# A change to a kernel

A Trainium2 kernel in raw Bass. Each change is traced through the code before it is run; then its result is given, and at the end why.

## The inputs

From the reference program:

~~~python
D_MODEL = 2048
BATCH = 1
SEQ = 256
DEPTH = 1
EPS = 1e-6
N_BRANCH = 3
BRANCH_WIDTH = D_MODEL // 4
SGU_GROUPS = 8
SGU_GROUP_DIM = BRANCH_WIDTH // SGU_GROUPS
SGU_CHUNK = 128
MOBA_HEADS = 8
MOBA_HEAD_DIM = BRANCH_WIDTH // MOBA_HEADS
MOBA_BLOCK = 256
MOBA_TOPK = 3
MOBA_QBLOCK = 64
POOL_WINDOWS = (2, 4, 8, 16)
POOL_GROUPS = 4
POOL_GROUP_DIM = BRANCH_WIDTH // POOL_GROUPS
IN_SPLIT_POINTS = tuple(BRANCH_WIDTH * i for i in range(1, 7))
IN_WIDTH = 6 * BRANCH_WIDTH + N_BRANCH * D_MODEL
D_FF = 11 * D_MODEL // 4
CONV_WIDTH = 3
N_MOD = 6
_first_inputs = first_inputs
_narrow_inputs = first_inputs
N_META = 16
MLA_HEADS = 16
Q_LORA = 512
KV_LORA = 512
QK_NOPE = 128
QK_ROPE = 64
V_HEAD = 128
ROPE_THETA = 10000.0
Q_BLOCK = 128
SSM_WIDTH = 1024
SSM_GROUP = 16
SSM_GROUPS = SSM_WIDTH // SSM_GROUP
SSM_STATE = 64
DT_MIN = 1e-3
DT_MAX = 1e-1
N_BRANCH_2 = 2
D_FF_2 = -(-8 * D_MODEL // (3 * 256)) * 256
OFF_Q = Q_LORA
OFF_KV = OFF_Q + KV_LORA
def setup_inputs(seed=0):
    out = dict(first_inputs(seed))
    for name, value in second_inputs(seed + 1).items():
        if name != "x":
            out[name + "_2"] = value
    return out
def setup_inputs(seed=0):
    import zlib
    import numpy as np
    out = dict(_drawn_inputs(seed))
    spreads = {}
    factors = {'meta_tokens_2': 8.0,
     'norm_mix_2': 8.0,
     'w_in_2': 4.114,
     'norm_q_2': 8.0,
     'w_q_up_2': 8.0,
     'norm_kv_2': 8.0,
     'w_kv_up_2': 7.282,
     'w_attn_proj_2': 7.275,
     'ssm_lambda_re_2': 64.0,
     'ssm_lambda_im_2': 64.0,
     'ssm_log_step_2': 64.0,
     'ssm_b_re_2': 64.0,
     'ssm_b_im_2': 64.0,
     'ssm_c_re_2': 64.0,
     'ssm_c_im_2': 64.0,
     'ssm_d_2': 5.05,
     'w_glu_val_2': 4.436,
     'w_glu_gate_2': 8.0,
     'w_out_2': 3.797,
     'norm_ffn_2': 64.0,
     'norm_final_2': 7.662}
    for name, (base, spread) in spreads.items():
        noise = np.random.default_rng([zlib.crc32(name.encode()), seed]).standard_normal(out[name].shape)
        drawn = base * np.exp(spread * noise) if base else spread * noise
        out[name] = __import__('jax').numpy.asarray(drawn.astype(out[name].dtype))
    for name, factor in factors.items():
        out[name] = (out[name] * factor).astype(out[name].dtype)
    return out
~~~

## The kernel

This version passes the check below. Parts that the changes do not touch are left out, as marked.

~~~python
from contextlib import ExitStack, contextmanager
import numpy as np
import concourse.bass as bass
from concourse import mybir
F32 = mybir.dt.float32
F32R = mybir.dt.float32r
ALU = mybir.AluOpType
ACT = mybir.ActivationFunctionType
AX = mybir.AxisListType
P = 128
D = 2048
KD = D // P
S = 256
# ... lines 14 to 19 stand in the diff
NMOD = 6
FF = 5632
KF = FF // P
FC = FF // 256
EPS = 1e-6
HEADS1, DH1 = 8, 64
HEADS2, NOPE, ROPE = 16, 128, 64
SCALE1 = DH1 ** -0.5
SCALE2 = (NOPE + ROPE) ** -0.5
LAT = 512
SSM = 1024
KS = SSM // P
NST = 32
CH4 = 4
NCH = L // CH4
MCH = META // CH4
OCH = S // CH4
NB4 = 4
NA4 = NCH // NB4
NEG = -1.0e30
TWO_PI = float(2 * np.pi)
CH_OUT1 = 18 + 12
CH_DOWN1 = 18 + 12 + 4 + FC
SSQ_LAT = 4
CH_DOWN2 = CH_DOWN1 + 4 + 4 + 8 + 4 + 8 + 4 + FC
CH_OUT2 = CH_DOWN2 - FC - 4
R_OUT1, R_META, R_DOWN1, NORMS_X3 = 3, 5, 6, 10
BRANCH = 6
V_, U_, Z_, Q_, K_, VA_ = range(BRANCH)
ROUNDS1 = ["mod0", "ws0", "ws1", "mod1", "sgu0", "sgu1", "mod2", "qk0", "p0", "p1", "mod3", "p2", "p3", "qk1",
           "p4", "mod4", "p5", "p6", "p7", "qk2", "mod5", "p8", "p9", "p10", "p11", "qk3", "mod6",
           "p12", "p13", "p14", "mod7", "p15", "mod_rows1", "mod8"]
R1 = {n: 8 + i for i, n in enumerate(ROUNDS1)}
R_MERGE = 8 + len(ROUNDS1)
CH_GATES2 = 18 + 12 + 4 + FC + 4 + 4
DOWN_TILES = [4] * 8 + [3] * 4
G_IN1, G_MERGE, G_OUT1, G_UP, G_DOWN = 72, 12, 16, 88, 48
G_IN2, G_HEADS, G_PROJ, G_GLU, G_OUT2 = 48, 16, 16, 16, 16
N_GROUPS = G_IN1 + G_MERGE + G_OUT1 + G_UP + G_DOWN + G_IN2 + G_HEADS + G_PROJ + G_GLU + G_OUT2 + G_UP + G_DOWN
G_BEFORE_HEADS = G_IN1 + G_MERGE + G_OUT1 + G_UP + G_DOWN + G_IN2
N_FRONT = 2 * D // C * (KD // GK)
A_IN, A_OUT, A_UP = 36, 12, 16
class Tally:
    def __init__(self):
        self.base, self.k, self.i, self.per = 0, 0, None, 0
    @property
    def n(self):
        if self.i is None:
            return self.base + self.k
        return self.i * self.per + (self.base + self.k)
    @property
    def slot(self):
        return self.base + self.k
    def on_bank(self, b):
        if self.i is None:
            return (self.base + self.k + 1 - b) // 2
        return self.i * (self.per // 2) + (self.base + self.k + 1 - b) // 2
    def early(self, n):
        return self.i is None and self.base + self.k < n
    def add(self, n=1):
        self.k += n
@contextmanager
def engine_loop(eng, times, *tallies):
    with eng.Fori(0, times) as i:
        for t, per in tallies:
            t.base, t.k, t.i, t.per = t.base + t.k, 0, i, per
        yield i
        for t, per in tallies:
            assert t.k == per, [(a.k, b) for a, b in tallies]
    for t, per in tallies:
        t.base, t.k, t.i = t.base + per * times, 0, None
class Chain:
    def __init__(self, eng, sem):
        self.eng, self.sem, self.t = eng, sem, Tally()
    def __call__(self, ins):
        ins.then_inc(self.sem, 1)
        self.t.add()
        self.eng.wait_ge(self.sem, self.t.n)
def block_program(nc, a, out):
    with ExitStack() as ctx:
        base = (nc.sbuf_base + 255) // 256 * 256
        K = 1024
        def at(name, shape, kb, dt=F32):
            size = int(np.prod(shape[1:])) * 4
            assert base + kb * K + size <= nc.sbuf_usable_end, (name, kb)
            return nc.alloc_sbuf_tensor_at(name, shape, dt, offset=base + int(kb * K))
        sems = {}
        def sem(name):
            if name not in sems:
                sems[name] = ctx.enter_context(nc.semaphore(name))
            return sems[name]
        raw = at("w_raw", [P, 4, GK, C], 0)
        whi = at("w_hi", [P, 4, GK, C], 32, F32R)
        wlo = at("w_lo", [P, 4, GK, C], 0, F32R)
        x = at("x_res", [P, TT, D], 64)
        pos = [80.0]
        def small(name, shape, dt=F32):
            t = at(name, shape, pos[0], dt)
            pos[0] += (int(np.prod(shape[1:])) * 4 + 31) // 32 * 32 / K
            return t
        ident = small("ident", [P, P])
        brow = small("bias_rows", [P, 2, C])
        wconv = small("conv_taps", [P, FC, 4, 4])
        mcol = small("mod_cols", [P, (NMOD - 2) * D // P])
        ones = small("ones", [P, 1])
        cond = small("cond", [P, KD])
        ssq = small("sumsq", [P, 8])
        rstd = small("rstd", [P, 8])
        mhalf = small("minus_half", [P, 8])
        sgub = small("sgu_b", [P, 8])
        pscale = small("pool_scale", [P, 4])
        nmax = small("neg_max", [P, 4])
        rsum = small("row_sum", [P, 4])
        rinv = small("row_inv", [P, 4])
        ssmd = small("ssm_d", [P, KS])
        B64 = 64 / K
        U = 86.75
        assert pos[0] <= U - 2 * B64, pos
        def u(name, shape, kb, dt=F32):
            return at(name, shape, U + kb, dt)
        ada1 = [u(f"ada1_{j}", [P, GK, C], 104 + 8 * j) for j in range(2)]
        macc1 = [u(f"mod_sum1_{j}", [P, C], 96 + 2 * j) for j in range(2)]
        ada2 = [u(f"ada2_{j}", [P, GK, C], 16 + 8 * j) for j in range(2)]
        macc2 = [u(f"mod_sum2_{j}", [P, C], 48 + 2 * j) for j in range(3)]
        ada3 = [u("ada3_0", [P, GK, C], 68), u("ada3_1", [P, GK, C], 112)]
        macc3 = [u("mod_sum3_0", [P, C], 66), u("mod_sum3_1", [P, C], 110)]
        modr3 = u("mod_rows3", [D // P, P], 75.5)
        X0 = 64 - U
        h1T = [u("h1T_hi", [P, KD, S], 0, F32R), u("h1T_lo", [P, KD, S], 16, F32R)]
        pg = u("proj", [P, BRANCH, TT, C], 32)
        gs1 = [u(f"gates_out{j}", [P, TT, C], 56 + 4 * j) for j in range(2)]
        gb1 = [u(f"gates_in{j}", [P, TT, C], 32 + 4 * j) for j in range(3)]
        h1 = u("h1", [P, TT, D], 56)
        tril = u("tril", [P, P], 88)
        row1, rowT1 = u("row1", [P, 2, D], 32), u("rowT1", [P, D], 48)
        y3T = [u("y3T_hi", [P, 3, 4, S], 64, F32R), u("y3T_lo", [P, 3, 4, S], 76, F32R)]
        wsn = u("sgu_w", [P, 8, P], 56)
        wsT = u("sgu_wT", [P, 8, P], 60)
        yp = u("pool_y", [P, 4, S], 88)
        sgug = u("sgu_g", [P, BW], 92)
        dist = u("alibi_dist", [P, TT, S], 94)
        qkT = u("qkT", [P, 2, 4, P], 100)
        poolm = u("pool_m", [P, 4, TT, S], X0)
        poolw = u("pool_w", [P, 4, P], X0 + 8)
        pooledT = u("pooledT", [P, 4, S], X0 + 10)
        sc1 = u("scores1", [P, 2, S], X0 + 14)
        pT1 = u("probsT1", [P, 2, S], X0 + 10)
        merged = u("merged", [P, TT, D], 0)
        mgT = [u("mgT_hi", [P, KD, S], 88, F32R), u("mgT_lo", [P, KD, S], 104, F32R)]
        mtmp = u("merge_tmp", [P, TT, C], 44)
        y1 = u("y1", [P, TT, D], 56)
        rowA2, rowB2 = u("rowA2", [P, D], 0), u("rowB2", [P, D], 8)
        scol2 = u("scale_cols2", [P, 2, KD], 72)
        sums1 = u("sums1", [P, TT, 4], 72.25)
        modt2 = u("mod_tmp2", [P, 2, S], 74)
        h2T = [u("h2T_hi", [P, KD, S], -B64, F32R), u("h2T_lo", [P, KD, S], 16 - B64, F32R)]
        hid = [u("hid_hi", [P, KF, S], 32, F32R), u("hid_lo", [P, KF, S], 76, F32R)]
        y2 = u("y2", [P, TT, D], 0)
# ... lines 178 to 185 stand in the diff
        krw = u("kr_w", [P, KD, ROPE], 80)
        krwh = u("kr_w_hi", [P, KD, ROPE], 84, F32R)
        krwl = u("kr_w_lo", [P, KD, ROPE], 88, F32R)
# ... lines 189 to 199 stand in the diff
        Pt = u("phase_p", [P, 2, NST, NA4], X0 + 8)
        Qt = u("phase_q", [P, 2, NST, NB4], X0 + 12.25)
        scol = u("ssm_cols", [P, 12, NST], X0 + 13.25)
        lpow = u("lam_pow", [P, 2, NST, 5], 22.875)
        braw = u("ssm_b", [P, 2, NST, 16], 0)
        btmp = u("ssm_bt", [P, 2, NST, 16], 4)
        ptmp = u("phase_tmp2", [P, 2, NST, 8], 24.125)
        ys = u("ys", [P, NST, OCH], 0)
        U2 = u("u_steps", [P, NST, NCH], 8)
        W4 = [u(f"turn_{j}", [P, 2, 4, NCH], 16.5 + 2.125 * j) for j in range(2)]
        mgt = [u(f"decay_{j}", [P, 4, NCH], 20.75 + 1.0625 * j) for j in range(2)]
        vv = u("ssm_v", [P, 2, 4, NCH], 24.125)
        zz = u("ssm_z", [P, 2, 4, NCH], 26.25)
        xx = u("ssm_x", [P, 2, 4, OCH], 28.375)
        c5 = [u(f"c_pow{j}", [P, 2, 4, 5 * 32], 74.25 + 5 * j) for j in range(2)]
        bsrc = u("b_pow", [P, 2, 4, CH4 * 32], 84.25)
        bpT = u("b_powT", [P, 2, 4, P], 88.25)
# ... lines 217 to 223 stand in the diff
        attf = u("att_cols", [P, KD, S], 32)
        qnT = [u("qnT0", [P, 2, S], 48), u("qnT1", [P, 2, S], 66)]
        qrt = u("q_rope_tmp", [P, S], 50)
        qrT = [u("qrT0", [P, S], 51), u("qrT1", [P, S], 68)]
        knT = [u("knT0", [P, 2, L], 52), u("knT1", [P, 2, L], 69)]
# ... lines 229 to 235 stand in the diff
        mxT = [u("mxT_hi", [P, KD, S], 66, F32R), u("mxT_lo", [P, KD, S], 82, F32R)]
        fin = u("fin", [P, TT, D], 0)
        rowF = u("rowF", [P, D], 16)
        acc = [ctx.enter_context(nc.psum_tensor(f"acc{i}", [P, 2, C], F32)) for i in range(2)]
        tp = [ctx.enter_context(nc.psum_tensor(f"tp{i}", [P, C], F32)) for i in range(2)]
        ms = [ctx.enter_context(nc.psum_tensor(f"ms{i}", [P, C], F32)) for i in range(2)]
        block = ctx.enter_context(nc.Block())
        raw_in = [sem(f"raw_in{i}") for i in range(4)]
        ada_used, hi_made, lo_made, pe_used = sem("ada_used"), sem("hi_made"), sem("lo_made"), sem("pe_used")
        ada_in = [sem("ada_in0"), sem("ada_in1")]
        mod_used, mod_acc, mod_sum = sem("mod_used"), sem("mod_acc"), sem("mod_sum")
        acc_free = sem("acc_free")
        g1_saved = [sem("g1_saved0"), sem("g1_saved1")]
        tp_full, tp_hi = sem("tp_full"), sem("tp_hi")
        tp_free = [sem("tp_free0"), sem("tp_free1")]
        vt = brow[:].rearrange("p a b -> p (a b)")[:, 0:8 * NCH].rearrange("p (r q c) -> p r q c", r=2, q=4)
        sqj = brow[:, 0]
        gcol, gmix = mcol[:, 0:KD], mcol[:, KD:2 * KD]
        wflat = wconv[:].rearrange("p a b c -> p (a b c)")
        metaT = wflat[:, 0:KD * META].rearrange("p (k s) -> p k s", s=META)
        sums2 = wflat[:, 256:264].rearrange("p (t c) -> p t c", c=4)
        rrow = wconv[:].rearrange("p a b c -> p (a b c)")[:, 0:S]
        modr1 = wconv[0:2 * D // P].rearrange("p a b c -> p (a b c)")[:, 0:P]
        zc = brow[:].rearrange("p a b -> p (a b)").rearrange("p (f s) -> p f s", f=4)
        def cols(t, n, w=C):
            return t[:, :, n * w:(n + 1) * w]
        def bank(n):
            return acc[n % 2]
        @block.sync
        def _(sp):
            def load(slot, src):
                sp.dma_start(raw[:, slot].rearrange("p k c -> p (k c)"), src).then_inc(raw_in[slot], 16)
            def row(t, g):
                return t[bass.ds(g, 1)].rearrange("g p n -> (g p) n")
            for j in range(4):
                load(j, a["ada_stream"][j])
            with sp.Fori(1, N_FRONT // 4) as i:
                for j in range(4):
                    sp.wait_ge(ada_used, (i - 1) * 4 + j + 1)
                    load(j, row(a["ada_stream"], i * 4 + j))
            for j in range(4):
                sp.wait_ge(ada_used, N_FRONT - 3 + j)
                load(j, a["w_stream"][j])
            def load_ada(dst, slot, src):
                sp.dma_start(dst[slot][:].rearrange("p k c -> p (k c)"), src).then_inc(ada_in[slot], 16)
            for j in range(2):
                load_ada(ada1, j, a["ada_stream"][N_FRONT + j])
            for s in range(G_IN1):
                sp.wait_ge(pe_used, s + 1)
                load(s % 4, a["w_stream"][s + 4])
                r = s // 2 - 1
                if s % 2 == 0 and s and r + 2 < A_IN:
                    sp.wait_ge(mod_used, r + 1)
                    load_ada(ada1, r % 2, a["ada_stream"][N_FRONT + r + 2])
                n = s // 4 - BRANCH - 1
                if s % 4 == 3 and n >= 0:
                    sp.wait_ge(sem("g1_act"), n + 1)
                    sp.dma_start(a["g1_dram"][n], gs1[n % 2][:]).then_inc(g1_saved[n % 2], 16)
            for s in range(G_MERGE):
                sp.wait_ge(pe_used, G_IN1 + s + 1)
                load(s % 4, a["w_stream"][G_IN1 + s + 4])
                if s == 3:
                    n = 4 * 3 - 1
                    sp.wait_ge(sem("g1_act"), n + 1)
                    sp.dma_start(a["g1_dram"][n], gs1[n % 2][:]).then_inc(g1_saved[n % 2], 16)
            for j in range(2):
                load_ada(ada2, j, a["ada_stream"][N_FRONT + A_IN + j])
            for s in range(G_OUT1):
                g_ = G_IN1 + G_MERGE + s
                sp.wait_ge(pe_used, g_ + 1)
                load(s % 4, a["w_stream"][g_ + 4])
                if s + 2 < A_OUT:
                    sp.wait_ge(mod_used, A_IN + s + 1)
                    load_ada(ada2, s % 2, a["ada_stream"][N_FRONT + A_IN + s + 2])
            def stream(g0, g1):
                with sp.Fori(0, (g1 - g0) // 4) as i:
                    for j in range(4):
                        sp.wait_ge(pe_used, i * 4 + (g0 + j + 1))
                        load(j, row(a["w_stream"], i * 4 + (g0 + j + 4)))
            def one(g_):
# ... lines 316 to 343 left out
            for n in range(8):
# ... lines 345 to 347 left out
                sp.dma_start(a["g_dram"][n], gst[n % 2][:]).then_inc(sem("g_saved"), 16)
# ... lines 349 to 384 left out
        def _(pool):
            chain = Chain(pool, sem("pool_chain"))
# ... lines 387 to 413 left out
            def bias_row(n):
                fetch(f"brow{n % 2}", brow[:, n % 2], bc(a["b_in"][0, n * C:(n + 1) * C]))
# ... lines 416 to 521 left out
            rsqrt_mean(LAT, [(P, 0, 2)])
            rsqrt_mean(LAT, [(P, 3, 5), (META, 5, 6)])
            fetch("mask2", mask2[:], a["mask2"])
# ... lines 525 to 529 left out
            fetch("eyek", eyek[:], a["eyek"])
            for r in range(2):
                fetch("ropeT", ropeT[r][:], a["rope_cols"][:, r])
# ... lines 533 to 668 left out
        def _(act):
            chain = Chain(act, sem("act_chain"))
# ... lines 671 to 697 left out
            turns_hi(h1T[0], KD)
# ... lines 699 to 732 left out
            for r in range(2):
                copy_round(R1[f"ws{r}"], wsT[:, 4 * r:4 * r + 4].rearrange("p a b -> p (a b)"), C)
# ... lines 735 to 804 left out
            def hi_mod(n):
                for k in range(2 * n, 2 * n + 2):
                    act.wait_ge(tp_full, rounds.n + 1)
                    for q in range(2):
                        kk = 2 * k + q
                        ins = sc.activation(h2T[0][:, kk], tp[rounds.slot % 2][:, q * S:(q + 1) * S], ACT.Identity,
                                            scale=scol2[:, 0, kk:kk + 1], bias=mcol[:, KD + kk:KD + kk + 1])
# ... lines 812 to 878 left out
            for n in range(4):
                for q in range(12):
                    if n and q == 2:
                        down_squares(n - 1)
                    if n == 1 and q == 4:
                        act.wait_ge(sem("ld_rows4"), 48)
                        for c in range(4):
                            ins = sc.activation(sqj[:META], nmeta[:, c * C:(c + 1) * C], ACT.Square, accum_out=rsum[:META, c:c + 1])
# ... lines 887 to 894 left out
            sc.activation(nT[0][:, :, 0:META], metaT, ACT.Copy).then_inc(sem("in2_hi"), 1)
# ... lines 896 to 898 left out
            hi_gain(nT[0], gmix, 0, META)
            normed(y2, 2, 7, R_DOWN1 + 1)
            hi_gain(nT[0], gmix, 1, META)
            split()
            normed(y2, 3, 8, R_DOWN1 + 1)
            hi_gain(nT[0], gmix, 2, META)
            hi_gain(nT[0], gmix, 3, META)
# ... lines 906 to 912 left out
            squares(lambda k: qlat[:, k], lambda k: latsq[:], P, (0, 1)).then_inc(sem("ssq"), 1)
            act.wait_ge(sem("lat"), 2)
            act.wait_ge(sem("ssq"), SSQ_LAT)
            squares(lambda k: kvlat[:, k], lambda k: latsq[:], P, (3, 4), True)
            squares(lambda k: kvlat[:META, 2], lambda k: latsq[:META, :], META, (5,)).then_inc(sem("ssq"), 1)
# ... lines 918 to 920 left out
            for k in range(2):
                turn_hi(qlT[0][:, 2 * k:2 * k + 2].rearrange("p a b -> p (a b)"))
            for k in range(4):
                turn_hi(kvT[0][:, k], L)
# ... lines 925 to 927 left out
            def gates(n):
# ... lines 929 to 933 left out
                chain(sc.activation(gst[n % 2][:], bank(n)[:], ACT.Sigmoid))
# ... lines 935 to 948 left out
            def k_copy(j):
                act.wait_ge(sem("kn_full"), j + 1)
                sc.activation(knT[j % 2][:], acc[1][:, :, 0:L], ACT.Copy).then_inc(sem("kn"), 1)
# ... lines 952 to 954 left out
            def b_copy():
                for r in range(2):
                    turn_copy([(bpT[:, r].rearrange("p q c -> p (q c)"), P, 0, C)])
# ... lines 958 to 1071 left out
        def _(dve):
# ... lines 1073 to 1112 left out
            for n in range(2 * D // C):
                c = slice(n % 4 * C, (n % 4 + 1) * C)
# ... lines 1115 to 1129 left out
            turns_lo(h1T, KD)
# ... lines 1131 to 1144 left out
            def evac(c):
# ... lines 1146 to 1151 left out
                v.tensor_tensor(o, bank(c)[:], brow[:, c % 2:c % 2 + 1, :].to_broadcast([P, TT, C]), ALU.add).then_inc(acc_free, 1)
# ... lines 1153 to 1285 left out
            def gained(y, n, row):
                b = bank(chunks.slot)
                chunks.add()
                v.tensor_tensor(cols(y, n), b[:], row[:, n * C:(n + 1) * C].unsqueeze(1).to_broadcast([P, TT, C]),
# ... lines 1290 to 1295 left out
            def lo_mod(n):
                for k in range(2 * n, 2 * n + 2):
                    dve.wait_ge(tp_hi, los.n + 1)
                    for q in range(2):
                        kk = 2 * k + q
                        ins = v.tensor_scalar(modt2[:, q], tp[rounds.slot % 2][:, q * S:(q + 1) * S], scol2[:, 0, kk:kk + 1],
                                              mcol[:, KD + kk:KD + kk + 1], ALU.mult, ALU.add)
# ... lines 1303 to 1318 left out
            for n in range(4):
                for g in range(4):
# ... lines 1321 to 1331 left out
                    if n == 3 and g == 1:
# ... lines 1333 to 1335 left out
                        v.scalar_tensor_tensor(scol2[:, 0], mcol[:, 2 * KD:3 * KD], 1.0, scol2[:, 1], ALU.add, ALU.mult).then_inc(sem("mod_cols"), 1)
# ... lines 1337 to 1400 left out
            for n in range(4):
                for q in range(12):
# ... lines 1403 to 1408 left out
                    if n == 2 and q == 4:
                        dve.wait_ge(sem("ld_cols"), 32)
                        dve.wait_ge(tp_full, rounds.n + 1)
                        chain(v.tensor_tensor(metaT, tp[rounds.slot % 2][:, 0:KD * META].rearrange("p (k s) -> p k s", s=META),
                                              gmix.unsqueeze(2).to_broadcast([P, KD, META]), ALU.mult))
# ... lines 1414 to 1424 left out
            v.tensor_tensor(nT[1][:, :, 0:META], metaT, nT[0][:, :, 0:META].bitcast(F32), ALU.subtract).then_inc(sem("in2_lo"), 1)
            lo_gain(nT[1], nT[0], gmix, 0, META)
            lo_gain(nT[1], nT[0], gmix, 1, META)
            split()
            lo_gain(nT[1], nT[0], gmix, 2, META)
            lo_gain(nT[1], nT[0], gmix, 3, META)
# ... lines 1431 to 1450 left out
            v.tensor_copy(krT[0:ROPE, :], ms[1][0:ROPE, 0:L]).then_inc(sem("kr_copied"), 1)
# ... lines 1452 to 1474 left out
            for n in range(2):
                b = finish()
                for j in range(4):
                    src = b[:, j, 0:L] if j < 2 else (tp, ms)[n][j - 2][:, 0:L]
# ... lines 1479 to 1481 left out
            turn_copy([(krT[:], P, 0, L)])
            for k in range(2):
                turn_lo(*(d[:, 2 * k:2 * k + 2].rearrange("p a b -> p (a b)") for d in (qlT[1], qlT[0])))
            for k in range(4):
                turn_lo(kvT[1][:, k], kvT[0][:, k], L)
# ... lines 1487 to 1567 left out
            def q_rotate(j):
                dve.wait_ge(pe_used, G_BEFORE_HEADS + 2 * j + 1)
                v.tensor_tensor(qrt[:], acc[0][:, 1, S:2 * S], ropeT[1][:], ALU.mult)
                chain(v.tensor_tensor(qrT[j % 2][:], acc[0][:, 1, 0:S], ropeT[0][:], ALU.mult))
# ... lines 1572 to 1575 left out
            def local_nat(j):
# ... lines 1577 to 1579 left out
                chain(v.scalar_tensor_tensor(knat[:], eyek[:], ssmd[:, j:j + 1], tp[rounds.slot % 2][:, 0:P], ALU.mult, ALU.add))
# ... lines 1581 to 1583 left out
            def unit(n):
                w = META + (n % 2 + 1) * P
                dve.wait_ge(sem("sc_full"), units.n + 1)
                softmax_in(sc2, w, ms[n % 2][:, 0:w], SCALE2, mask2[:, n % 2, 0:w])
# ... lines 1588 to 1702 left out
            for n in range(4):
# ... lines 1704 to 1715 left out
                chain(tt(cols(fin, n), cols(x, n), rowF[:, n * C:(n + 1) * C].unsqueeze(1).to_broadcast([P, TT, C]), ALU.mult))
# ... lines 1717 to 1720 left out
        def _(pe):
# ... lines 1722 to 1760 left out
            def cols_chunk(xT, ahead=None):
                b = begin_chunk()[:].rearrange("p a (b s) -> p (a b) s", s=S)
                for g in range(KD // GK):
# ... lines 1764 to 1766 left out
                    for f in range(4):
                        for q in range(GK):
                            k = g * GK + q
                            ins = three(b[:, f], whi[:, s, q, f * P:(f + 1) * P], wlo[:, s, q, f * P:(f + 1) * P],
                                        xT[0][:, k], xT[1][:, k], k == 0 and f % 2 == 0, k == KD - 1, True)
# ... lines 1772 to 1790 left out
            def mods():
                for n in range(2):
                    if not modc.early(2):
                        pe.wait_ge(sem("mod_evac"), modc.n - 1)
                    for g in range(4):
                        pe.wait_ge(raw_in[g], (modc.n + 1) * 16)
                        for q in range(GK):
                            k = g * GK + q
                            ins = mm(ms[n][:], cond[:, k:k + 1].to_broadcast([P, P]), raw[:, g, q], start=k == 0, stop=k == KD - 1)
# ... lines 1800 to 1811 left out
            def rows_group(b, xT, g):
                s = begin_group()
                for t in range(TT):
                    for q in range(GK):
                        k = g * GK + q
                        ins = three(b[:, t], xT[0][:, k, t * P:(t + 1) * P], xT[1][:, k, t * P:(t + 1) * P],
                                    whi[:, s, q], wlo[:, s, q], k == 0, k == KD - 1)
# ... lines 1819 to 2023 left out
            for n in range(4):
                if n == 2:
                    pe.wait_ge(sem("row4"), 2)
                    turn([(nmeta[:, k * P:(k + 1) * P], k * META) for k in range(KD)])
                rows_chunk(hid, TT, DOWN_TILES, hidden=FC)
            rows_chunk(nT, TT, [4] * 4, META, ahead=quarters(y2, 4))
            pe.wait_ge(sem("in2_lo"), 2)
            for k in range(KD):
                ins = three(ms[1][0:ROPE, 0:L], krwh[:, k], krwl[:, k], nT[0][:, k], nT[1][:, k], k == 0, k == KD - 1)
            ins.then_inc(sem("kr"), 1)
            def kr_turn(g):
                if g == 1:
                    pe.wait_ge(sem("kr_copied"), 1)
                    turn([(krT[0:ROPE, META:META + P], 0), (krT[0:ROPE, META + P:L], ROPE), (krT[0:ROPE, 0:META], 2 * ROPE)])
            rows_chunk(nT, TT, [4] * 4, META, meta=ms[0], ahead=kr_turn)
            turned()
            for n in range(2):
                b = begin_chunk()
                banks = [b[:, 0, 0:L], b[:, 1, 0:L]] + [t[:, 0:L] for t in (tp, ms)[n]]
                for g in range(KD // GK):
                    s = begin_group()
                    for f in range(4):
                        for q in range(GK):
                            k = g * GK + q
                            ins = three(banks[f], whi[:, s, q, f * P:(f + 1) * P], wlo[:, s, q, f * P:(f + 1) * P],
                                        nT[0][:, k], nT[1][:, k], k == 0, k == KD - 1)
# ... lines 2050 to 2059 left out
            with engine_loop(pe, 4, (m, 8), (chunks, 2)) as i:
                for _ in range(2):
                    rows_chunk(nT, TT, [4] * 4, META)
            turned()
            def q_nope(j):
# ... lines 2065 to 2067 left out
                for h in range(2):
                    for q in range(GK):
                        ins = three(acc[0][:, 0, h * S:(h + 1) * S], whi[:, s, q, h * P:(h + 1) * P], wlo[:, s, q, h * P:(h + 1) * P],
                                    qlT[0][:, q], qlT[1][:, q], q == 0, q == GK - 1)
                ins.then_inc(sem("qn_full"), 1)
            def q_rope(j):
# ... lines 2074 to 2077 left out
                for r in range(2):
                    for q in range(GK):
                        c0 = (2 + r) * P
                        ins = three(acc[0][:, 1, r * S:(r + 1) * S], whi[:, s, q, c0:c0 + P], wlo[:, s, q, c0:c0 + P],
                                    qlT[0][:, q], qlT[1][:, q], q == 0, q == GK - 1)
                end_group(ins)
            def k_nope(j):
# ... lines 2085 to 2087 left out
                for h in range(2):
                    for q in range(GK):
                        ins = three(acc[1][:, h, 0:L], whi[:, s, q, h * P:(h + 1) * P], wlo[:, s, q, h * P:(h + 1) * P],
                                    kvT[0][:, q], kvT[1][:, q], q == 0, q == GK - 1)
                ins.then_inc(sem("kn_full"), 1)
            def v_rows(j):
                s = m.slot % 4
                pe.wait_ge(sem("qn"), j + 1)
                for t in range(TT):
                    for q in range(GK):
                        c0 = META + t * P
                        ins = three(acc[0][:, 0, t * S:(t + 1) * S], kvT[0][:, q, c0:c0 + P], kvT[1][:, q, c0:c0 + P],
                                    whi[:, s, q, 2 * P:4 * P], wlo[:, s, q, 2 * P:4 * P], q == 0, q == GK - 1)
                ins.then_inc(sem("v_full"), 1)
            def v_meta(j):
# ... lines 2103 to 2106 left out
                for q in range(GK):
                    ins = three(acc[0][0:META, 1, 2 * P:4 * P], kvT[0][:, q, 0:META], kvT[1][:, q, 0:META],
# ... lines 2109 to 2123 left out
            def scores(j, n):
# ... lines 2125 to 2135 left out
                mm(bk[:, 0:w], qrT[j % 2][h * ROPE:(h + 1) * ROPE, qt * P:(qt + 1) * P],
                   krT[h * ROPE:(h + 1) * ROPE, 0:w], start=False, stop=True).then_inc(sem("sc_full"), 1)
# ... lines 2138 to 2273 left out
def kernel(**inputs):
# ... lines 2275 to 2278 left out
    def groups(w, tiles=None, width=C):
# ... lines 2280 to 2282 left out
        for c in range(0, n, width):
            k0 = 0
            for t in tiles:
                b = np.zeros((P, GK, C), w.dtype)
                b[:, :t, :width] = w[k0 * P:(k0 + t) * P, c:c + width].reshape(t, P, width).transpose(1, 0, 2)
                res.append(b.reshape(P, GK * C))
# ... lines 2289 to 2300 left out
    wq = g["w_q_up_2"].reshape(LAT, HEADS2 // 2, 2, NOPE + ROPE)
    wq = np.concatenate([wq[..., :NOPE].reshape(LAT, HEADS2 // 2, -1), wq[..., NOPE:].reshape(LAT, HEADS2 // 2, -1),
                         np.roll(wq[..., NOPE:], ROPE // 2, -1).reshape(LAT, HEADS2 // 2, -1)], -1).reshape(LAT, -1)
    wkv = g["w_kv_up_2"].reshape(LAT, HEADS2 // 2, 2, 2, NOPE).transpose(0, 1, 3, 2, 4).reshape(LAT, -1)
    off_kr, off_u = 2 * LAT, 2 * LAT + ROPE
    order = [1, 0, 5, 2, 3, 4]
    branch = lambda w: np.concatenate([w[..., i * BW:(i + 1) * BW] for i in order] + [w[..., BRANCH * BW:]], -1)
    stream = (groups(branch(g["w_in"]))
# ... lines 2309 to 2312 left out
              + groups(w_in2[:, :2 * LAT]) + groups(w_in2[:, off_u:])
# ... lines 2314 to 2324 left out
    feed["c"] = f["c"][0].reshape(KD, P).T
# ... lines 2326 to 2330 left out
    feed["g_pre_ffn"] = g["g_pre_ffn"].reshape(KD, P).T
    feed["sgu_g"] = g["sgu_norm_g"]
    feed["norm_mix"], feed["norm_q"], feed["norm_kv"] = g["norm_mix_2"].reshape(KD, P).T, g["norm_q_2"], g["norm_kv_2"]
    feed["norm_ffn"], feed["norm_final"] = g["norm_ffn_2"].reshape(KD, P).T, f["norm_final_2"]
# ... lines 2335 to 2341 left out
    feed["w_kr"] = w_in2[:, off_kr:off_kr + ROPE].reshape(KD, P, ROPE).transpose(1, 0, 2)
# ... lines 2343 to 2359 left out
    pos = np.arange(L)
    m2 = np.where(pos[None] <= tok[:, None] + META, 0.0, NEG).astype(one)
    feed["mask2"] = m2.reshape(TT, P, L).transpose(1, 0, 2)
# ... lines 2363 to 2373 left out
    feed["eyek"] = np.concatenate([np.tile(np.eye(32, dtype=one), (4, 1)), np.zeros((P, P - 32), one)], 1)
# ... lines 2375 to 2379 left out
    aps["g_dram"] = nc.dram_tensor("g_dram", (8, P, TT, C), F32, kind="Internal").ap()
    aps["k_dram"] = nc.dram_tensor("k_dram", (KS, P, P), F32, kind="Internal").ap()
    aps["y_dram"] = nc.dram_tensor("y_dram", (P, KS, CH4, OCH), F32, kind="Internal").ap()
    aps["g1_dram"] = nc.dram_tensor("g1_dram", (12, P, TT, C), F32, kind="Internal").ap()
# ... lines 2384 to 2388 left out
~~~

## The check

Each version is built for the chip and then run in the instruction-level simulator with its race detector on. The run must end, and the outputs must be finite and agree with the reference within bounds. A version can fail by a data race, a semaphore race, a deadlock, NaN or inf, wrong values, a read of memory that it has not written, or a refusal by the build. The simulator fills memory that was never written with NaN and refuses most reads of bytes that still belong to an earlier tile.

## Change 1, to the kernel above

~~~diff
--- before.py
+++ after.py
@@ -14,6 +14,7 @@
 TT = S // P
 META = 16
 L = S + META
+LP = 320
 C = 512
 GK = 4
 BW = 512
@@ -178,8 +179,8 @@
         rowA3, rowB3 = u("rowA3", [P, D], 16), u("rowB3", [P, D], 24)
         n2 = u("n2", [P, TT, D], 0)
         nmeta = u("n_meta", [META, D], 24)
-        nT = [u("nT_hi", [P, KD, L], 32, F32R), u("nT_lo", [P, KD, L], 49, F32R)]
-        gst = [u(f"gate_stage{j}", [P, TT, C], 66 + 4 * j) for j in range(2)]
+        nT = [u("nT_hi", [P, KD, LP], 32, F32R)[:, :, LP - L:], u("nT_lo", [P, KD, LP], 52, F32R)[:, :, LP - L:]]
+        gst = [u(f"gate_stage{j}", [P, TT, C], 88.25 - 62 * j) for j in range(2)]
         qlat = u("q_lat", [P, TT, LAT], 0)
         kvlat = u("kv_lat", [P, 3, LAT], 4)
         krn = u("k_rope", [P, 3, 2, ROPE], 10)
@@ -189,11 +190,11 @@
         grow2 = u("g_rows2", [P, 2, LAT], 25)
         rope = u("rope_tab", [P, 2, 3, 32], 17)
         ropet = u("rope_tmp", [P, 4, 4, 32], 29)
-        qlT = [u("qlT_hi", [P, 4, S], 98, F32R), u("qlT_lo", [P, 4, S], 102, F32R)]
-        kvT = [u("kvT_hi", [P, 4, L], 106, F32R), u("kvT_lo", [P, 4, L], 110.25, F32R)]
-        krT = u("krT", [P, L], 114.5)
-        mask2 = u("mask2", [P, TT, L], 115.5625)
-        latsq = u("lat_sq", [P, LAT], 117.75)
+        qlT = [u("qlT_hi", [P, 4, S], 98.25 - B64, F32R), u("qlT_lo", [P, 4, S], 102.25 - B64, F32R)]
+        kvT = [u("kvT_hi", [P, 4, LP], 106.25, F32R)[:, :, LP - L:], u("kvT_lo", [P, 4, LP], 111.25, F32R)[:, :, LP - L:]]
+        krT = u("krT", [P, L], 116.25)
+        mask2 = u("mask2", [P, TT, L], 117.3125)
+        latsq = u("lat_sq", [P, LAT], 117.3125)
         uT = u("uT", [P, KS, CH4, NCH], 84.25)
         bb = u("bb", [P, 2, NST, 16], X0)
         cc = u("cc", [P, 2, NST, 16], X0 + 4)
@@ -217,7 +218,7 @@
         ml = [u(f"local{j}", [P, 4, P], 92.25 + 2 * j) for j in range(2)]
         knat = u("local_nat", [P, P], 96.25)
         tmp1, tmp2 = u("pool_tmp1", [P, 320], 96.75), u("pool_tmp2", [P, 320], 30.375)
-        eyek = u("eye_local", [P, P], 117.75)
+        eyek = u("eye_local", [P, P], 120.4375)
         ysn = u("ys_nat", [P, KS, CH4, OCH], 66)
         gbuf = [u(f"gate_back{j}", [P, TT, C], 74 + 4 * j) for j in range(2)]
         ysT = [u("ysT_hi", [P, KS, S], 32, F32R), u("ysT_lo", [P, KS, S], 40, F32R)]
@@ -229,7 +230,7 @@
         vn2 = [u("v2_0", [P, 3, 2 * NOPE], 54.25), u("v2_1", [P, 3, 2 * NOPE], 71.25)]
         sc2 = u("scores2", [P, 2, L], 57.25)
         pT2 = u("probsT2", [P, 2, 3 * P], 59.5)
-        ropeT = [u("rope_cos", [P, S], X0 + 14.75), u("rope_sin", [P, S], 118.25)]
+        ropeT = [u("rope_cos", [P, S], X0 + 14.75), u("rope_sin", [P, S], 119.4375)]
         attT = [u("attT_hi", [P, KD, S], 98, F32R), u("attT_lo", [P, KD, S], X0, F32R)]
         mix2 = u("mix2", [P, TT, D], 48)
         gtmp = u("glu_tmp", [P, 2, TT, C], 24)
~~~

### Trace

1. The hunks, in diff order.
 - `LP = 320` is a new constant beside `L = 272`.
 - `nT` becomes two [P, 16, 320] tensors at 32 and 52, viewed from column 48. `gst` moves from 66 and 70 to 88.25 and 26.25.
 - `qlT` moves to 98.1875 and 102.1875. `kvT` becomes [P, 4, 320] at 106.25 and 111.25, viewed from column 48. `krT` moves to 116.25, `mask2` to 117.3125, `latsq` to 117.3125.
 - `eyek` moves to 120.4375.
 - `ropeT[1]` moves to 119.4375.
 No semaphore, wait, PSUM bank or engine instruction is altered.

2. Slices and shapes. `u(...)[:, :, LP - L:]` runs over columns 48 to 319, 272 columns, which equals L. Uses include `nT[0][:, k]`, `nT[0][:, :, 0:META]`, `kvT[0][:, q, c0:c0 + P]` and `kvT[0][:, k]`. At t = 1, `c0 = 16 + 128 = 144`, ending at 272, inside the view. Token column 16 sits at physical column 64. The only printed flattening, `rearrange("p a b -> p (a b)")`, is on `qlT` and keeps S = 256 without padding. The matmul operands keep a contiguous last dimension. Padding columns 0 to 47 are never named by a printed read, so no unwritten bytes enter.

3. `nT` sizes. 16 × 320 × 4 = 20480 bytes, 20 KiB. High is 32 to 52, low is 52 to 72. Do 66 to 72, newly used, hold something live? `hid_hi` is 32 to 76, and both old and new `nT` lie wholly inside it. The first `nT` writes, `sc.activation(nT[0][:, :, 0:META], ...)` and the later gains, stand after the down loop, which reads all of `hid`. The old range already needed the end of those reads, since low k of `hid_hi` is read in every one of the four chunks. In the last chunk k = 34 to 39 (66 to 72) is read later than k = 33. The split of `y2` after chunk n = 3 feeds the gains, but the first meta write could in principle come earlier; lines 887 to 894 and 896 to 898 are left out. Old `nT_hi` and `nT_lo` writes needed PE finished with k up to 33, and DOWN_TILES groups k by 4 and then 3: k = 32 to 34 is group 8, 35 to 37 group 9, 38 to 40 group 10. The printed lines show no wait on a partial group, and the gains after `normed(y2, 2, 7, ...)` follow chunk evacuation. The non-meta low columns cannot predate the last chunk's evacuation of `y2`; for the meta columns the wait is unseen.

4. `macc3_0` (66 to 68), `ada3_0` (68 to 76) and `modr3` (75.5) also lie there. They share bytes with the tail of `hid_hi`, so they are dead once `hid` is complete. `nT` comes after `hid`. That closes.

5. The high block in bytes. `qlT_hi` is 98.1875 to 102.1875 and `qlT_lo` to 106.1875. `kvT_hi` is 4 × 320 × 4 = 5120 bytes, 106.25 to 111.25, and `kvT_lo` goes to 116.25. `krT` takes 1088 bytes, to 117.3125. `mask2` takes 2176 bytes, to 119.4375. `ropeT[1]` takes 1024, to 120.4375. `eyek` takes 512, to 120.9375. Below, `tmp1` ends at 96.75 + 1.25 = 98.0, short of 98.1875. Among the moved tensors, the only overlap inside the block is `latsq` with `mask2`.

6. Space. U + 120.9375 = 207.6875 KiB, which is 212672 bytes. The Trainium skill's SBUF page puts the usable part after the DMA-descriptor scratch near 208 KiB, 212992 bytes, so about 320 bytes remain for `base` past that scratch. `base` is a multiple of 256, so, counted from the end of the scratch, 0 or 256 fits and 512 would not. The passing code reached 206.75 KiB. The value of `nc.sbuf_base` is not printed; a small one fits.

7. `latsq` under `mask2`. ACT writes `latsq` as the Square output, and its last user is `squares(... (5,)).then_inc(sem("ssq"), 1)`. Pool issues `fetch("mask2", ...)` after `rsqrt_mean(LAT, [(P, 3, 5), (META, 5, 6)])`. That call consumes columns 3 to 5 of the sums, so it must follow the same increment, although its body is left out. ACT is a strict FIFO per the Trainium skill's ScalarE page, and the increment rides the last square. So the mask lands after the scratch writes. The first q squares precede the wait for `SSQ_LAT = 4` on the same queue. `eyek` and `ropeT[1]` formerly overlapped `latsq` and now do not. This order closes.

8. `krT` at 116.25 is written by `v.tensor_copy(krT[0:ROPE, :], ms[1]...)` after the `kr` matmuls, which come after all `hid` reads on PE. `hid_lo` (to 120) is dead. `latsq` begins exactly where `krT` ends.

9. `gst[1]`, 26.25 to 30.25. Earlier tenants include `rowB3` (24 to 32), `nmeta`, `grow2` (25 to 29) and `ropet` (29 to 31). Does a gate sigmoid come after their last read? PE runs the gate chunks after the turns of the latents and the rotated key, which need the gains and rope results. ACT's `gates(n)` consumes those chunks. `lpow` ends at 24.125 and `ptmp` at 26.125, below 26.25, so phase tables built alongside do not touch it. `tmp2` begins at 30.375. Later tenants include `zz` from 26.25 and `xx` from 28.375. They need the last odd save done; the waits in the left-out lines decide that.

10. `gst[0]`, 88.25 to 92.25. `krwl` (88 to 92) is read only by the `kr` matmuls, long before. `uT` is 8 × 4 × 68 × 4 = 8704 bytes, 84.25 to 92.75, so the stage lies on live-looking bytes. Is `uT` already moved into `U2` when `gates(0)` writes? The writer is the two U chunks ahead of the gate loop; its reader and the waits in `gates` (929 to 933) are left out. `bpT` has exactly the stage's range and is written by ACT's `b_copy` in the later section. The eight stages go out through `g_saved`, formerly also needed before `qnT1`, `qrT1`, `knT1` and `vn2_1` reused 66 to 74. No printed line shows a missing order.

11. The vacated 66 to 72 is now read by PE until the last gate chunk. Head writers there, such as `qnT[1]`, follow head matmuls on PE, which stand after the gate loop in program order, and matmuls complete in order. This closes.

12. Weighing. The slices, the packed block and the scratch sharing hold up. The riskiest new access is `gst[0]` over `uT`, with `gst[1]` before `zz` second; the printed facts nearest to closing them are the gate loop following the latent turns and the `g_saved` increments, which leave part unseen. A failure there would be a data race, and a build refusal is possible only with a larger `base`. The forecast is a pass with real doubt.

Verdict before the run: it passes the check (chance of passing: 63 in 100).

### Result

The version passed the check. It also gave the right result on a Trainium2 chip.

## Why change 1 passed

A near version failed with a data race:

~~~text
RaceCondition: Single-core race (core 0)
WRITE(gate_stage1_129) without proper synchronization with prior op READ(phase_tmp2_155) which is Pool instruction #207, but this WRITE is only synchronized with Pool instructions through #107.
Prior Instruction I-1440 :  PL TensorTensor wait:S[pool_chain]>=104 out=[dt.float32@phase_tmp2_155_set+259:[[512, 128], [8, 32]]] in=[dt.float32@phase_tmp2_155_set+259:[[512, 128], [8, 32]], dt.float32@phase_tmp2_155_set+260:[[512, 128], [8, 32]]] op=AluOpType.add  update:S[pool_chain]++1
[cut]
~~~

From that version to this one:

~~~diff
--- before.py
+++ after.py
@@ -181,5 +181,5 @@
         nmeta = u("n_meta", [META, D], 24)
         nT = [u("nT_hi", [P, KD, LP], 32, F32R)[:, :, LP - L:], u("nT_lo", [P, KD, LP], 52, F32R)[:, :, LP - L:]]
-        gst = [u(f"gate_stage{j}", [P, TT, C], 12 + 14 * j) for j in range(2)]
+        gst = [u(f"gate_stage{j}", [P, TT, C], 88.25 - 62 * j) for j in range(2)]
         qlat = u("q_lat", [P, TT, LAT], 0)
         kvlat = u("kv_lat", [P, 3, LAT], 4)
~~~

The place that decides between the two versions is the second gate stage beside Pool's phase scratch. `ptmp = u("phase_tmp2", [P, 2, NST, 8], 24.125)` holds 2 × 32 × 8 × 4 = 2048 bytes, so it spans 24.125 to 26.125. The line `gst = [u(f"gate_stage{j}", [P, TT, C], 88.25 - 62 * j) for j in range(2)]` puts stage 1 at 26.25 to 30.25, which leaves 128 bytes clear.

The near version's `12 + 14 * j` put stage 1 at 26, over the last 128 bytes (32 floats) of `phase_tmp2`. The Pool add in the message reads from float 259 with step 8 and count 32, up to float 507. Its last four elements, 483, 491, 499 and 507, fall in floats 480 to 511. The gate write was ordered with Pool only through #107, while that add is #207.

Nothing in the changed line adds a wait. Disjoint bytes remove the need for one against this scratch. The rule comes from the message: overlapping accesses on two engines, at least one of them a write, need an order.

Stage 0 also left 12 to 16, inside `U2` (8 to 16.5). The message does not name that pair, so a hazard there is only likely. Its new range, 88.25 to 92.25, lies over `uT` (84.25 to 92.75). The protecting waits are not printed, but the simulator passed and the chip gave the right result.

The trace in hindsight. The forecast was right. Step 9 decided it: "`ptmp` at 26.125, below 26.25" is the exact clearance the near version lacked. Step 12 nevertheless ranked "`gst[0]` over `uT`" first and this region second.

Step 2 is false in "The only printed flattening": the same pattern is also printed on `wsT` and `brow`; it is the only one on a buffer this change resizes or moves. Step 7 is false in "per the Trainium skill's ScalarE page": the strict FIFO is stated on the TensorE and PSUM pages. Step 4 is false in placing `modr3` in 66 to 72: it spans 75.5 to 76, beyond the new `nT`, which does not affect the outcome.

Steps 3, 7, 9 and 10 rested partly on left-out lines, and step 6 on an unprinted base. The pass settles the build's space, and in the simulator the order of the meta columns, the mask over `latsq`, `uT`, and `zz` and `xx`.

To carry over. When a staging buffer written by one engine moves next to another engine's scratch, compute both end offsets in bytes, since a 128-byte overlap is enough for a race. Where the new range does share bytes with a tensor such as `uT`, look for the wait that orders them.
